# A change to a kernel

A Trainium2 kernel in Tile for eight cores. Each change is traced through the code before it is run; then its result is given, and at the end why.

## The inputs

From the reference program:

~~~python
D_MODEL = 1024
BATCH = 1
SEQ = 256
DEPTH = 2
N_META = 16
CHUNK = 128
PAD = CHUNK - N_META
EPS = 1e-6
CONV_A_WIDTH = D_MODEL
CONV_A_K = 3
SSD_HEAD_DIM = 64
SSD_HEADS = D_MODEL // SSD_HEAD_DIM
SSD_INNER = SSD_HEADS * SSD_HEAD_DIM
SSD_GROUPS = 4
SSD_STATE = 128
SSD_CONV_K = 4
SSD_CONV_DIM = SSD_INNER + 2 * SSD_GROUPS * SSD_STATE
RET_HEADS = 4
RET_QK_DIM = 256
RET_V_DIM = D_MODEL // RET_HEADS
RET_WIDTH = RET_HEADS * RET_V_DIM
ROPE_BASE = 10000.0
SB_HEADS = 8
SB_HEAD_DIM = D_MODEL // SB_HEADS
SB_WIDTH = SB_HEADS * SB_HEAD_DIM
N_BRANCH = 4
BRANCH_WIDTH = D_MODEL
D_FF = ((8 * D_MODEL // 3 + 255) // 256) * 256
IN_SIZES = (
    CONV_A_WIDTH, CONV_A_WIDTH, CONV_A_WIDTH,
    SSD_INNER, SSD_CONV_DIM, SSD_HEADS,
    RET_HEADS * RET_QK_DIM, RET_HEADS * RET_QK_DIM,
    RET_WIDTH, RET_WIDTH,
    SB_WIDTH, SB_WIDTH, SB_WIDTH,
    N_BRANCH * D_MODEL,
)
IN_WIDTH = sum(IN_SIZES)
IN_SPLITS = tuple(np.cumsum(IN_SIZES)[:-1].tolist())
def setup_float32(seed: int = 0) -> dict:
    key = jax.random.key(0)
    ks = jax.random.split(key, 18)
    f32 = jnp.float32
    def nrm(k, shape, scale):
        return jax.random.normal(k, shape, f32) * scale
    dt0 = jnp.exp(jax.random.uniform(ks[6], (DEPTH, SSD_HEADS), f32, math.log(1e-3), math.log(1e-1)))
    return {
        'x': nrm(ks[0], (BATCH, SEQ, D_MODEL), 1.0),
        'meta': nrm(ks[1], (N_META, D_MODEL), 1.0),
        'w_in': nrm(ks[2], (DEPTH, D_MODEL, IN_WIDTH), D_MODEL ** -0.5),
        'conv_a': nrm(ks[3], (DEPTH, CONV_A_K, CONV_A_WIDTH), CONV_A_K ** -0.5),
        'ssd_conv_w': nrm(ks[4], (DEPTH, SSD_CONV_K, SSD_CONV_DIM), SSD_CONV_K ** -0.5),
        'ssd_conv_b': nrm(ks[5], (DEPTH, SSD_CONV_DIM), 0.02),
        'ssd_dt_bias': dt0 + jnp.log(-jnp.expm1(-dt0)),
        'ssd_a_log': jnp.log(jax.random.uniform(ks[7], (DEPTH, SSD_HEADS), f32, 1.0, 16.0)),
        'ssd_d': 1.0 + nrm(ks[8], (DEPTH, SSD_HEADS), 0.1),
        'ssd_norm': 1.0 + nrm(ks[9], (DEPTH, SSD_INNER), 0.02),
        'w_branch': nrm(ks[10], (DEPTH, N_BRANCH, BRANCH_WIDTH, D_MODEL), BRANCH_WIDTH ** -0.5),
        'w_out': nrm(ks[11], (DEPTH, D_MODEL, D_MODEL), D_MODEL ** -0.5),
        'w_ffn_in': nrm(ks[12], (DEPTH, D_MODEL, 2 * D_FF), D_MODEL ** -0.5),
        'w_ffn_out': nrm(ks[13], (DEPTH, D_FF, D_MODEL), D_FF ** -0.5),
        'norm_mix_pre': 1.0 + nrm(ks[14], (DEPTH, D_MODEL), 0.02),
        'norm_mix_post': 1.0 + nrm(ks[15], (DEPTH, D_MODEL), 0.02),
        'norm_ffn_pre': 1.0 + nrm(ks[16], (DEPTH, D_MODEL), 0.02),
        'norm_ffn_post': 1.0 + nrm(ks[17], (DEPTH, D_MODEL), 0.02),
    }
def setup_float32(seed=0):
    import zlib
    import numpy as np
    out = dict(_drawn_inputs(seed))
    spreads = {}
    factors = {'ssd_norm': 3.81, 'norm_ffn_post': 3.22}
    for name, (base, spread) in spreads.items():
        noise = np.random.default_rng([zlib.crc32(name.encode()), seed]).standard_normal(out[name].shape)
        drawn = base * np.exp(spread * noise) if base else spread * noise
        out[name] = __import__('jax').numpy.asarray(drawn.astype(out[name].dtype))
    for name, factor in factors.items():
        out[name] = (out[name] * factor).astype(out[name].dtype)
    return out
def setup_inputs():
    return {k: jnp.asarray(v).astype(jnp.bfloat16) for k, v in setup_float32(0).items()}
~~~

## The kernel

This version passes the check below. Parts that the changes do not touch are left out, as marked.

~~~python
import math
import numpy as np
import ml_dtypes
import concourse.bass as bass
from concourse import mybir
from concourse.kernels.custom_comms.mesh import (
    tile_mesh_allgather_device,
    tile_mesh_alltoall_device,
)
BF = mybir.dt.bfloat16
F32 = mybir.dt.float32
AF = mybir.ActivationFunctionType
OP = mybir.AluOpType
# ... lines 14 to 16 left out
D = 1024
NT = 272
EPS = 1e-6
CHUNKS = [(0, 128), (128, 144)]
SBLK = [(0, 128), (128, 72), (200, 72)]
NL = 2
# ... lines 23 to 76 left out
def kernel(tc, ins, outs):
    nc = tc.nc
    V, S, P, PE = nc.vector, nc.scalar, nc.gpsimd, nc.tensor
    pid = nc.partition_id()
    pr = pid // 2
# ... lines 82 to 86 left out
    with ExitStack() as es:
        cp = es.enter_context(tc.sbuf_pool(name="cst", bufs=1))
        wp = es.enter_context(tc.sbuf_pool(name="wts", bufs=1))
        st = es.enter_context(tc.sbuf_pool(name="state", bufs=1))
        pp = es.enter_context(tc.psum_pool(name="ps", bufs=4))
        PB = {"pm": 3, "pf": 3, "pr": 1, "pd": 1}
        def PS(dt=F32, tag="pm"):
            return pp.tile([128, 512 if dt == F32 else 1024], dt, tag=tag, name=tag, bufs=PB[tag])
# ... lines 95 to 99 left out
        cb = cp.tile([128, big.shape[1]], BF, name="cb")
# ... lines 101 to 103 left out
        ident = C("ident")
# ... lines 105 to 136 left out
        alg = cp.tile([128, NL, 4], BF, name="alg")
# ... lines 138 to 145 left out
        W = [{} for _ in range(NL)]
        def kv(l):
            return ins["w_in"][l].rearrange("(k p) c -> p k c", p=128)
        par = pid % 2
# ... lines 150 to 152 left out
        def seg(l, dst, even, odd, width=256):
            weng[0].dma_start(out=dst, in_=kv(l)[:, :, bass.ds(pr * width + sel(even, odd), width)])
        weng = [nc.sync]
        def load(l, *keys):
            w = W[l]
            w1 = kv(l)
            for key in keys:
                if key in ("s1a", "s1b", "s1c", "s2a", "gt"):
                    w[key] = wp.tile([128, 8, 256 if key == "s1c" else 512], BF, tag=f"w{key}", name=f"w{key}{l}")
                if key == "s1a":
                    seg(l, w["s1a"][:, :, 0:256], ORQ, OA + 1024)
                    seg(l, w["s1a"][:, :, 256:512], ORK, OA + 2048)
                elif key == "s1b":
                    seg(l, w["s1b"][:, :, 0:256], ORV, OXBC)
                    for i, (ev, od) in enumerate([(OSV, OXBC + 1024), (OSV + 128, OXBC + 1536)]):
                        o = pr * 128 + epar * pr * 128 + sel(ev, od)
                        weng[0].dma_start(out=w["s1b"][:, :, 256 + i * 128 : 384 + i * 128], in_=w1[:, :, bass.ds(o, 128)])
                    w["dt"] = wp.tile([128, 8, 4], BF, name=f"wdt{l}")
                    seg(l, w["dt"][:, :, :], ODT, ODT, 4)
                elif key == "s2a":
                    seg(l, w["s2a"][:, :, 0:256], OSQ, OZ)
                    seg(l, w["s2a"][:, :, 256:512], OSK, OZ)
                elif key == "s1c":
                    seg(l, w["s1c"][:, :, :], ORG, OA)
                elif key == "gt":
                    for i in range(2):
                        seg(l, w["gt"][:, :, i * 256 : i * 256 + 256], OGT + (2 + i) * 1024, OGT + i * 1024)
                elif key == "br":
                    w["br"] = wp.tile([128, 2, 8, 256], BF, name=f"wbr{l}")
                    bv = ins["w_branch"][l].rearrange("n (k p) c -> n p k c", p=128)
                    for i in range(2):
                        weng[0].dma_start(out=w["br"][:, i, :, :], in_=bv[bass.ds(sel(2 + i, i), 1), :, :, :].rearrange("o p k c -> (o p) k c"))
# ... lines 185 to 187 left out
                elif key in ("fg", "fu"):
                    if key == "fg":
                        w["fi"] = wp.tile([128, 8, 2 * FF], BF, tag=f"wfi{l}", name=f"wfi{l}")
                    fv = ins["w_ffn_in"][l].rearrange("(k p) c -> p k c", p=128)
                    q = 0 if key == "fg" else FF
                    weng[0].dma_start(out=w["fi"][:, :, q : q + FF], in_=fv[:, :, bass.ds(pid * FF + 8 * q, FF)])
                elif key == "fo":
                    w["fo"] = wp.tile([128, 3, D], BF, tag="wfo", name=f"wfo{l}")
                    weng[0].dma_start(out=w["fo"][:, 0:2, :], in_=ins["w_ffn_out"][l, 0:256, :].rearrange("(k p) c -> p k c", p=128))
                    weng[0].dma_start(out=w["fo"][0:96, 2, :], in_=ins["w_ffn_out"][l, 256:352, :])
        load(0, "s1a", "s1b", "s2a", "s1c", "gt", "br", "out", "fg", "fu", "fo")
        nc.scalar.dma_start(out=cb[:, 256:], in_=big_d[:, 256:])
# ... lines 200 to 203 left out
        ptn = PS(BF)
        PE.transpose(ptn[:, 0:16], prow0[:, :], ident[0:16, 0:16])
        V.tensor_copy(out=prn[:], in_=ptn[:, 0:16])
        prm = cp.tile([128, 128], F32, name="prm")
        prmb = cp.tile([128, 128], BF, name="prmb")
        nega = cp.tile([128, NL, 4], F32, name="nega")
        dga = cp.tile([128, 6, 128], BF, name="dga")
        dgx = cp.tile([128, 8, 128], BF, name="dgx")
        dgc = cp.tile([128, 8, 128], BF, name="dgc")
        dgd = cp.tile([128, 2, 128], BF, name="dgd")
        def params1():
# ... lines 215 to 226 stand in the diff
            for c, (t0, T) in enumerate(CHUNKS):
                tw = T // 8
                ps = PS()
                ob = own(c)
                for m in range(8):
                    for j, i in enumerate(ob):
                        s0, n = SBLK[i]
                        PE.matmul(
                            ps[:, m * tw : m * tw + tw],
                            lhsT=xt[i][0:n, m * 128 : m * 128 + 128],
                            rhs=idp[0:n, bass.ds(pid * tw + 72 - (s0 - t0), tw)],
                            start=j == 0,
                            stop=j == len(ob) - 1,
                        )
                V.tensor_copy(out=h32[c][:].rearrange("p m w -> p (m w)"), in_=ps[:, 0:T])
        def diags(l):
            for dst, col in [(dgx, prmb[:, RX + l * 8 : RX + l * 8 + 8]), (dgc, prmb[:, RC + l * 8 : RC + l * 8 + 8]),
                             (dgd, dsk[:, l, :]), (dga, prmb[:, RA + l * 6 : RA + l * 6 + 6])]:
                k = dst.shape[1]
                V.tensor_tensor(
                    out=dst[:],
                    in0=ident.unsqueeze(1).to_broadcast([128, k, 128]),
                    in1=col.unsqueeze(2).to_broadcast([128, k, 128]),
                    op=OP.mult,
# ... lines 251 to 253 left out
        def rstd(out, ss, n):
            np_ = out.shape[0]
            S.activation(out, ss, AF.Ln, bias=epsb[0:np_, :], scale=1.0 / n)
            S.activation(out, out, AF.Exp, scale=-0.5)
        def sigm(out, ps, tag):
            n, w = ps.shape
            c = tp.tile([128, 432 if tag == "ff" else 288], F32, tag="sgc" + tag, name="sgc", bufs=1 if tag == "ff" else 2)
            ca = c[0:n, 0:w]
            V.tensor_scalar(out=ca, in0=ps, scalar1=-40.0, scalar2=None, op0=OP.max)
            S.activation(ca, ca, AF.Exp, scale=-1.0)
            S.activation(ca, ca, AF.Ln, bias=1.0)
            S.activation(out, ca if len(out.shape) == 2 else ca.rearrange("p (b t) -> p b t", b=out.shape[1]), AF.Exp, scale=-1.0)
        def projg(hg, w, cols, T, tag):
            ps = PS(tag=tag)
            for b, c0 in enumerate(cols):
                for k in range(8):
                    PE.matmul(ps[:, b * T : b * T + T], lhsT=w[:, k, c0 : c0 + 128], rhs=hg[:, :, k, :], start=k == 0, stop=k == 7)
# ... lines 271 to 273 left out
        def tokrows(c, k, s0, n):
            t0, T = CHUNKS[c]
            return hgt[c][:, k, s0 - t0 : s0 - t0 + n]
        def own(c):
            t0, T = CHUNKS[c]
            return [i for i, (s0, n) in enumerate(SBLK) if t0 <= s0 < t0 + T]
        def upto(c):
            t0, T = CHUNKS[c]
            return [i for i, (s0, n) in enumerate(SBLK) if s0 < t0 + T]
        h32, hgm, hgf = [], [], []
        hgt = [st.tile([128, 8, T], BF, name=f"hgt{c}") for c, (t0, T) in enumerate(CHUNKS)]
        for c, (t0, T) in enumerate(CHUNKS):
            tw = T // 8
            h32.append(st.tile([128, 8, tw], F32, name=f"h32_{c}"))
            hgm.append([st.tile([128, 8, 8, tw], BF, name=f"hgm{c}_{l}") for l in range(1)])
            hgf.append([st.tile([128, 8, 8, tw], BF, name=f"hgf{c}_{l}") for l in range(1)])
        def init_h(c):
            t0, T = CHUNKS[c]
            tw = T // 8
            for i in own(c):
                s0, n = SBLK[i]
                x = xt[i]
# ... lines 296 to 304 stand in the diff
                nr = n // tw
                V.tensor_tensor(
                    out=hgm[c][0][:, r0 : r0 + nr, :, :].rearrange("p r m w -> p m r w"),
                    in0=pt[:, 0 : 8 * n].rearrange("p (m r w) -> p m r w", m=8, w=tw),
# ... lines 309 to 315 stand in the diff
        sbv = [st.tile([128, 256], BF, name=f"sbv{i}") for i in range(3)]
        ua = st.tile([128, 2, 2 + NT], BF, name="ua")
        xbp = st.tile([128, 4, 4 + NT], BF, name="xbp")
        xc = qkr
        sbq = xbp[:, 0:2, 4:]
        sbk = xbp[:, 2:4, 4:]
        xdt = vc
        acol = st.tile([128, 3, 4], F32, name="acol")
        nacol = st.tile([128, 3, 4], F32, name="nacol")
        ahl = st.tile([128, 3, 2, 4], BF, name="ahl")
        gsx = st.tile([128, 2, 144], BF, name="gsx")
        gsg = st.tile([128, 4, 144], BF, name="gsg")
        V.memset(ua[:, :, 0:2], 0.0)
        V.memset(xbp[:, :, 0:4], 0.0)
        V.memset(ahl[:], 0.0)
        ysend = [st.tile([128, 4, T], BF, name=f"ys{c}") for c, (t0, T) in enumerate(CHUNKS)]
        yrecv = [st.tile([128, 8, 4 * T], BF, name=f"yr{c}") for c, (t0, T) in enumerate(CHUNKS)]
        snd = [st.tile([128, 8, T], BF, name=f"snd{c}") for c, (t0, T) in enumerate(CHUNKS)]
        rcv = [st.tile([128, 8, T], BF, name=f"rcv{c}") for c, (t0, T) in enumerate(CHUNKS)]
        hnp = [st.tile([128, 8, T // 8], BF, name=f"hnp{c}") for c, (t0, T) in enumerate(CHUNKS)]
# ... lines 336 to 351 stand in the diff
                yield
            yield from g
        def slow(n, g):
            for _ in g:
                for _ in range(n):
                    yield
        def chain(*gs):
            for g in gs:
                yield from g
                yield
        def w2(ap, T):
            return ap.rearrange("p (b t) -> p b t", t=T)
        def group_rstd(sq, T, n, tag):
            ps = PS(tag=tag)
            for i in range(2):
                PE.matmul(ps[:, 0:T], lhsT=C("ones"), rhs=sq[:, i, :], start=i == 0, stop=i == 1)
            r = tp.tile([128, 144], F32, tag="grs", name="grs")
            rstd(r[:, 0:T], ps[:, 0:T], n)
            return r
        def silu_g(hg, w, cols, out, T, tag):
            ps = yield from projg(hg, w, cols, T, tag)
            W2 = 2 * T
            sg = tp.tile([128, 288], BF, tag="slu" + tag, name="slu")
            sigm(sg[:, 0:W2], ps[:, 0:W2], tag)
            V.tensor_tensor(out=out, in0=w2(ps[:, 0:W2], T), in1=w2(sg[:, 0:W2], T), op=OP.mult)
        def e_qk(l, c, hg):
            t0, T = CHUNKS[c]
            X = tp.tile([128, 4, 144], BF, tag="q4", name="rX", bufs=3)
            for g, cols in enumerate([(0, 256), (128, 384)]):
                ps = yield from projg(hg, W[l]["s1a"], cols, T, "pm")
                S.copy(X[:, 2 * g : 2 * g + 2, 0:T], w2(ps[:, 0 : 2 * T], T))
                yield
            A = tp.tile([128, 4, 144], BF, tag="q4", name="rA", bufs=3)
            B = tp.tile([128, 4, 144], BF, tag="q4", name="rB", bufs=3)
            cs = C("cos")[:, t0 : t0 + T].unsqueeze(1).to_broadcast([128, 4, T])
            sn = C("sin")[:, t0 : t0 + T].unsqueeze(1).to_broadcast([128, 4, T])
            V.tensor_tensor(out=A[:, :, 0:T], in0=X[:, :, 0:T], in1=cs, op=OP.mult)
            V.tensor_tensor(out=B[:, :, 0:T], in0=X[:, :, 0:T], in1=sn, op=OP.mult)
            V.tensor_tensor(out=qkr[:, 0:2, t0 : t0 + T], in0=A[:, 0:2, 0:T], in1=B[:, 2:4, 0:T], op=OP.subtract)
            V.tensor_tensor(out=qkr[:, 2:4, t0 : t0 + T], in0=A[:, 2:4, 0:T], in1=B[:, 0:2, 0:T], op=OP.add)
        def e_v(l, c, hg):
            for i in own(c):
                s0, n = SBLK[i]
                ps = PS()
                for k in range(8):
                    PE.matmul(ps[0:n, :], lhsT=tokrows(c, k, s0, n), rhs=W[l]["s1b"][:, k, :], start=k == 0, stop=k == 7)
                    if k == 3:
                        yield
                sm = tp.tile([128, 1], F32, tag="vsm", name="vsm")
                junk = tp.tile([128, 256], BF, tag="vjk", name="vjk")
                S.activation(junk[0:n, :], ps[0:n, 0:256], AF.Copy, accum_out=sm[0:n, :])
                V.tensor_scalar(out=sm[0:n, :], in0=sm[0:n, :], scalar1=-1.0 / 256, scalar2=None, op0=OP.mult)
                V.tensor_scalar(out=vc[i][0:n, :], in0=ps[0:n, 0:256], scalar1=sm[0:n, :], scalar2=None, op0=OP.add)
                V.tensor_copy(out=sbv[i][0:n, :], in_=ps[0:n, 256:512])
                yield
        def e_sq(l, c, hg):
            t0, T = CHUNKS[c]
            ps = yield from projg(hg, W[l]["s2a"], (0, 128), T, "pm")
            S.activation(sbq[:, :, t0 : t0 + T], w2(ps[:, 0 : 2 * T], T), AF.Copy, scale=128.0 ** -0.5)
            yield
            ps = yield from projg(hg, W[l]["s2a"], (256, 384), T, "pm")
            V.tensor_copy(out=sbk[:, :, t0 : t0 + T], in_=w2(ps[:, 0 : 2 * T], T))
        def e_ret(l, c):
# ... lines 415 to 444 left out
            sq = tp.tile([128, 2, 144], BF, tag="gsq", name="gsq")
# ... lines 446 to 456 left out
        def e_stick(l, c):
# ... lines 458 to 480 left out
            for q, (i, n, s0, a, tw, sp) in enumerate(sps):
                pc = PS()
                for h in range(2):
                    o = h * tw
                    PE.matmul(pc[0:n, o : o + tw], lhsT=sbk[:, h, s0 : s0 + n], rhs=sbq[:, h, a : a + tw], start=True, stop=False)
                    if s0 >= t0:
                        PE.matmul(pc[0:n, o : o + n], lhsT=ident[0:n, 0:n], rhs=C("negmask")[0:n, 0:n], start=False, stop=False)
                    for (i2, n2, s2, a2, tw2, sp2) in sps[:q]:
                        PE.matmul(
                            pc[0:n, o + a2 - a : o + a2 - a + tw2], lhsT=C("neg1")[0:n2, 0:n], rhs=sp2[0:n2, h * tw2 : h * tw2 + tw2], start=False, stop=False
                        )
                    PE.matmul(pc[0:n, o : o + tw], lhsT=C("negtri")[0:n, 0:n], rhs=sp[0:n, o : o + tw], start=False, stop=True)
                wt = tp.tile([128, 288], BF, tag=f"swt{i}", name="swt", bufs=1)
                S.activation(wt[0:n, 0 : 2 * tw], pc[0:n, 0 : 2 * tw], AF.Exp)
                out.append((i, n, a, tw, wt))
                yield
            po = PS()
            lst = out[::-1]
            for h in range(2):
                for j, (i, n, a, tw, wt) in enumerate(lst):
                    PE.matmul(
# ... lines 502 to 507 left out
            V.tensor_copy(out=ysend[c][:, 2:4, :], in_=w2(po[:, 0 : 2 * T], T))
        def o_xbc(l, c, hg):
            t0, T = CHUNKS[c]
            for g in range(2):
                ps = yield from projg(hg, W[l]["s1b"], (g * 256, g * 256 + 128), T, "pm")
                S.copy(xbp[:, 2 * g : 2 * g + 2, 4 + t0 : 4 + t0 + T], w2(ps[:, 0 : 2 * T], T))
# ... lines 514 to 519 left out
            for g in range(2):
                pv = PS()
                for i in range(2):
                    o = pv[:, i * T : i * T + T]
                    bi = RB + g * 4 + l * 2 + i
                    PE.matmul(o, lhsT=prow[:, :], rhs=ident[:, bi : bi + 1].to_broadcast([128, T]), start=True, stop=False)
                    for k in range(4):
                        PE.matmul(
# ... lines 528 to 533 left out
                sg = tp.tile([128, 288], BF, tag="xsg", name="xsg")
                sigm(sg[:, 0 : 2 * T], pv[:, 0 : 2 * T], "pm")
                V.tensor_tensor(out=xc[:, 2 * g : 2 * g + 2, t0 : t0 + T], in0=w2(pv[:, 0 : 2 * T], T), in1=w2(sg[:, 0 : 2 * T], T), op=OP.mult)
                yield
        dt_ = st.tile([128, 2, 4], F32, name="dt_")
        def o_dt(l, c, hg):
            t0, T = CHUNKS[c]
            ob = own(c)
            pd = PS()
            for j, i in enumerate(ob):
# ... lines 544 to 549 stand in the diff
            d3 = dt_[0:n, 0:nb, :]
            x3 = dtx[0:n, 0:nb, :]
            V.tensor_tensor(
                out=x3,
                in0=pd[0:n, 0 : nb * 4].rearrange("p (b h) -> p b h", h=4),
                in1=dtb[0:n, l, :].unsqueeze(1).to_broadcast([n, nb, 4]),
                op=OP.add,
            )
            V.tensor_scalar(out=d3, in0=x3, scalar1=40.0, scalar2=None, op0=OP.min)
            S.activation(d3, d3, AF.Exp)
            S.activation(d3, d3, AF.Ln, bias=1.0)
            V.tensor_tensor(out=d3, in0=d3, in1=x3, op=OP.max)
            V.tensor_tensor(out=x3, in0=d3, in1=nega[0:n, l, :].unsqueeze(1).to_broadcast([n, nb, 4]), op=OP.mult)
# ... lines 563 to 566 left out
            pa = PS()
            up_ = upto(c)
            for i in up_:
# ... lines 570 to 575 left out
                for j, m in srcs:
                    nj = SBLK[j][1]
                    for hl in range(2):
                        PE.matmul(
# ... lines 580 to 587 left out
                if s0 < t0:
                    V.tensor_scalar(out=nacol[0:n, i, :], in0=pa[0:n, i * 4 : i * 4 + 4], scalar1=-1.0, scalar2=None, op0=OP.mult)
        def o_xdt(l, c):
            for j, i in enumerate(own(c)):
                s0, n = SBLK[i]
                pt = PS(BF)
                for b in range(2):
                    PE.transpose(pt[0:n, b * 128 : b * 128 + 128], xc[:, b, s0 : s0 + n], ident)
                V.tensor_tensor(
                    out=xdt[i][0:n, :].rearrange("p (h q) -> p h q", h=4),
                    in0=pt[0:n, 0:256].rearrange("p (h q) -> p h q", h=4),
                    in1=dt_[0:n, j, :].unsqueeze(2).to_broadcast([n, 4, 64]),
                    op=OP.mult,
                )
                yield
        def o_cx(l, c, hg):
            t0, T = CHUNKS[c]
            pc = yield from projg(hg, W[l]["s1a"], (0, 128), T, "pm")
            cc = tp.tile([128, 288], F32, tag="spc0", name="acc", bufs=1)
            S.copy(cc[:, 0 : 2 * T], pc[:, 0 : 2 * T])
            yield
            px = yield from projg(hg, W[l]["s1a"], (256, 384), T, "pm")
            V.tensor_tensor(out=ua[:, :, 2 + t0 : 2 + t0 + T], in0=w2(cc[:, 0 : 2 * T], T), in1=w2(px[:, 0 : 2 * T], T), op=OP.mult)
        def o_b(l, c, hg):
            t0, T = CHUNKS[c]
            pb = yield from projg(hg, W[l]["s1c"], (0, 128), T, "pf")
            bb = tp.tile([128, 288], F32, tag="spc1", name="abb", bufs=1)
            S.copy(bb[:, 0 : 2 * T], pb[:, 0 : 2 * T])
            yield
            ps = PS(tag="pf")
            for i in range(2):
                for k in range(3):
                    PE.matmul(ps[:, i * T : i * T + T], lhsT=dga[:, k * 2 + i, :], rhs=ua[:, i, t0 + k : t0 + k + T], start=k == 0, stop=k == 2)
            V.tensor_tensor(out=ysend[c][:, 0:2, :], in0=w2(bb[:, 0 : 2 * T], T), in1=w2(ps[:, 0 : 2 * T], T), op=OP.mult)
        def o_ssd(l, c):
# ... lines 623 to 685 left out
            py = PS()
            for h in range(4):
                e, q0 = h // 2, (h % 2) * 64
                for j, (i, n, s0, a, tw, m) in enumerate(cbm):
                    PE.matmul(
# ... lines 691 to 696 left out
                PE.matmul(py[q0 : q0 + 64, e * T : e * T + T], lhsT=dgd[:, e, q0 : q0 + 64], rhs=xc[:, e, t0 : t0 + T], start=False, stop=True)
            y2 = tp.tile([128, 2, 144], BF, tag="ryg", name="ryg")
            V.tensor_tensor(out=y2[:, :, 0:T], in0=w2(py[:, 0 : 2 * T], T), in1=gsx[:, :, 0:T], op=OP.mult)
            sq = tp.tile([128, 2, 144], BF, tag="gsq", name="gsq")
            S.activation(sq[:, :, 0:T], y2[:, :, 0:T], AF.Square)
            yield
            r = group_rstd(sq[:, :, 0:T], T, 256, "pm")
            for e in range(2):
                rn = RN + l * 2 + e
                V.scalar_tensor_tensor(
                    out=ysend[c][:, 2 + e, :], in0=y2[:, e, 0:T], scalar=prm[:, rn : rn + 1], in1=r[:, 0:T], op0=OP.mult, op1=OP.mult
                )
        def silu_s(l, c, hg, key):
            t0, T = CHUNKS[c]
            yield from silu_g(hg, W[l][key], (0, 128), gsx[:, :, 0:T], T, "pf")
        def gates(l, c, hg, halves=(0, 1)):
            t0, T = CHUNKS[c]
            for m in halves:
                ps = yield from projg(hg, W[l]["gt"], (m * 128, 256 + m * 128), T, "pf")
                sigm(gsg[:, 2 * m : 2 * m + 2, 0:T], ps[:, 0 : 2 * T], "pf")
                yield
        mg = st.tile([128, 2, 144], BF, name="mg")
        def upmix(l, c, m):
            t0, T = CHUNKS[c]
            w = W[l]
            for par in arms():
                ps = PS()
                for s in range(2):
                    for k in range(8):
                        o = (2 * s + k % 2) * T
                        PE.matmul(
                            ps[:, s * T : s * T + T],
                            lhsT=w["br"][:, s, k, m * 128 : m * 128 + 128],
                            rhs=yrecv[c][:, 2 * (k // 2) + par, o : o + T],
                            start=k == 0,
                            stop=k == 7,
                        )
                p0 = tp.tile([128, 2, 144], F32, tag="up", name="up")
                V.tensor_tensor(out=p0[:, :, 0:T], in0=w2(ps[:, 0 : 2 * T], T), in1=gsg[:, 2 * m : 2 * m + 2, 0:T], op=OP.mult)
                V.tensor_tensor(out=mg[:, m, 0:T], in0=p0[:, 0, 0:T], in1=p0[:, 1, 0:T], op=OP.add)
        def mixout(l, c):
            T = CHUNKS[c][1]
            return spread(c, W[l]["out"], [128, 128], lambda j: mg[:, j, 0:T], "pm")
        fgs = st.tile([128, 432], BF, name="fgs")
        def ffn_gate(l, c):
            T = CHUNKS[c][1]
            pg = yield from projg(hgf[c][0], W[l]["fi"], (0, 128, 256), T, "pf")
# ... lines 744 to 763 stand in the diff
            per = 512 // T
            m = 0
            sv = snd[c][:].rearrange("p s (m w) -> p m s w", m=8)
            q = 0
            while m < 8:
                g = min(per, 8 - m)
                ps = PS(tag=tag)
                for b in range(g):
                    for j, n in enumerate(rows):
                        PE.matmul(
                            ps[:, b * T : b * T + T],
                            lhsT=w[0:n, j, (m + b) * 128 : (m + b) * 128 + 128],
                            rhs=rhs(j),
                            start=j == 0,
                            stop=j == len(rows) - 1,
                        )
                o = sv[:, m : m + g, :, :]
                i_ = ps[:, 0 : g * T].rearrange("p (g s w) -> p g s w", g=g, s=8)
                if q % 2 == 0:
                    V.tensor_copy(out=o, in_=i_)
                else:
                    S.copy(o, i_)
# ... lines 786 to 792 stand in the diff
            for r in range(8):
                PE.matmul(ps[:, 0:T], lhsT=ident, rhs=rcv[c][:, r, :], start=r == 0, stop=r == 7)
            sq = tp.tile([128, 144], BF, tag="nsq", name="nsq")
            S.activation(sq[:, 0:T], ps[:, 0:T], AF.Square)
            mw = tp.tile([128, 8, 18], F32, tag="nmw", name="nmw")
            V.tensor_tensor(
                out=mw[:, :, 0:tw],
                in0=ps[:, 0:T].rearrange("p (m w) -> p m w", m=8),
                in1=nrow(which, l).unsqueeze(2).to_broadcast([128, 8, tw]),
                op=OP.mult,
            )
            yield
            def stat(sq):
# ... lines 806 to 811 stand in the diff
            r1 = stat(sq)
            V.tensor_tensor(out=mw[:, :, 0:tw], in0=mw[:, :, 0:tw], in1=r1, op=OP.mult)
            V.tensor_tensor(out=h32[c][:], in0=h32[c][:], in1=mw[:, :, 0:tw], op=OP.add)
            if last:
                return
            nw = nrow(2, l) if which == 1 else prn[:, 8 * (l + 1) : 8 * (l + 2)]
            sq2 = tp.tile([128, 144], BF, tag="nsq", name="nsq")
            S.activation(sq2[:, 0:T].rearrange("p (m w) -> p m w", m=8), h32[c][:], AF.Square)
            hw = tp.tile([128, 8, 18], F32, tag="nmw", name="nmw")
            V.tensor_tensor(out=hw[:, :, 0:tw], in0=h32[c][:], in1=nw.unsqueeze(2).to_broadcast([128, 8, tw]), op=OP.mult)
            yield
            r2 = stat(sq2)
            V.tensor_tensor(out=hnp[c][:], in0=hw[:, :, 0:tw], in1=r2, op=OP.mult)
        def gather(dst, src):
            tile_mesh_allgather_device(tc, dst, src, "R p f -> S p R f", replica_groups=G8)
        def a2a(c):
            tile_mesh_alltoall_device(tc, rcv[c][:], snd[c][:], "R p S f -> S p R f", replica_groups=G8)
        def gather_h(dst, c):
            gather(dst[c][0][:].rearrange("p r m w -> p r (m w)"), hnp[c][:].rearrange("p m w -> p (m w)"))
        def gather_y(c):
            gather(yrecv[c][:], ysend[c][:].rearrange("p b t -> p (b t)"))
        def arms():
            for arm in tc.SwitchCoreId(ENG, n=128, alike=ALIKE):
                yield arm.logical % 2
        def finish_out(c):
            t0, T = CHUNKS[c]
            tw = T // 8
            hob = tp.tile([128, 8, tw], BF, name=f"hob{c}")
            V.tensor_copy(out=hob[:], in_=h32[c][:])
            g = 4 * tw
            pt = PS(BF)
            for hf in range(2):
                PE.transpose(pt[0:g, hf * 128 : hf * 128 + 128], hob[:, hf * 4 : hf * 4 + 4, :].rearrange("p m w -> p (m w)"), ident)
            ot = tp.tile([g, 256], BF, name=f"ot{c}", tag=f"ot{c}", bufs=1)
            V.tensor_copy(out=ot[:], in_=pt[0:g, 0:256])
            og = st.tile([g, 8, 256], BF, name=f"og{c}")
            gather(og[:], ot[:])
            r0 = 1 if c == 0 else 0
            o0 = 0 if c == 0 else 112
            for mm in range(4):
                dst = outs[0][0, o0 : o0 + (8 - r0) * tw, :].rearrange("(r w) (h m d) -> m w r h d", w=tw, h=2, m=4)[mm]
                for hf in range(2):
                    eng = nc.sync if (mm + hf) % 2 == 0 else nc.scalar
# ... lines 855 to 955 stand in the diff
~~~

## The check

Each version is built for the chip and then run in the instruction-level simulator with its race detector on. The run must end, and the outputs must be finite and agree with the reference within bounds. A version can fail by a data race, a semaphore race, a deadlock, NaN or inf, wrong values, a read of memory that it has not written, or a refusal by the build. The simulator fills memory that was never written with NaN and refuses most reads of bytes that still belong to an earlier tile. Tile gives a tile its slot at its first write; tiles of one tag take their slots in the order in which the code first writes them, while other ready work may be reordered; a deadlock over slots is found when the kernel is built.

## Change 1, to the kernel above

~~~diff
--- before.py
+++ after.py
@@ -215,12 +215,11 @@
             ptp = PS(BF)
             PE.transpose(ptp[:, 0:128], prow[:, :], ident)
             V.tensor_copy(out=prmb[:], in_=ptp[:, 0:128])
-            S.activation(nega[:], alg[:], AF.Exp)
-            V.tensor_scalar(out=nega[:], in0=nega[:], scalar1=-1.0, scalar2=None, op0=OP.mult)
         def params2():
             ptp = PS(BF)
             PE.transpose(ptp[:, 0:128], prow2[:, :], ident)
             V.tensor_copy(out=prm[:], in_=ptp[:, 0:128])
+        def own_h():
             idp = cp.tile([128, 240], BF, name="idp")
             V.memset(idp[:], 0.0)
             V.tensor_copy(out=idp[:, 72:200], in_=ident)
@@ -296,9 +295,11 @@
                 ss = cp.tile([128, 1], F32, name=f"xss{i}")
                 xn = xnt[i % 2]
                 S.activation(xn[0:n, :], x[0:n, :], AF.Square, accum_out=ss[0:n, :])
+                yield
                 rstd(ss[0:n, :], ss[0:n, :], D)
                 V.tensor_scalar(out=xn[0:n, :], in0=x[0:n, :], scalar1=ss[0:n, :], scalar2=None, op0=OP.mult)
-                pt = PS(BF)
+                yield
+                pt = PS(BF, "pr")
                 for m in range(8):
                     PE.transpose(pt[:, m * n : m * n + n], xn[0:n, m * 128 : m * 128 + 128], ident[0:n, 0:n])
                 r0 = (s0 - t0) // tw
@@ -309,7 +310,9 @@
                     in1=prn[:, 0:8].unsqueeze(2).unsqueeze(3).to_broadcast([128, 8, nr, tw]),
                     op=OP.mult,
                 )
-        init_h(0)
+                yield
+        for _ in init_h(0):
+            pass
         tp = es.enter_context(tc.sbuf_pool(name="tmp", bufs=2, reuse_waits="tile"))
         qkr = st.tile([128, 4, NT], BF, name="qkr")
         vc = [st.tile([128, 256], BF, name=f"vc{i}") for i in range(3)]
@@ -336,16 +339,22 @@
         NCH = range(len(CHUNKS))
         ENG = [ET.PE, ET.DVE, ET.Activation]
         pd = PS(tag="pd")
-        def warm(n):
+        def warm(n, t):
             for _ in range(n):
-                PE.matmul(pd[:, :], lhsT=ident, rhs=cb[:, 0:512], start=True, stop=True)
+                PE.matmul(pd[:, 0 : t.shape[1]], lhsT=ident, rhs=t, start=True, stop=True)
         def drain(*gens):
             gens = [g for g in gens if g is not None]
+            def nm(g):
+                n = g.__name__
+                while g is not None and hasattr(g, "gi_yieldfrom"):
+                    if g.__name__ not in ("chain","lead","slow","part_a2","projg","silu_g"): n = g.__name__
+                    g = g.gi_yieldfrom
+                return n
             while gens:
                 for g in list(gens):
-                    try:
-                        next(g)
-                    except StopIteration:
+                    with nc.named_scope("ST_" + nm(g)):
+                        r_ = next(g, "END")
+                    if r_ == "END":
                         gens.remove(g)
         def lead(n, g):
             for _ in range(n):
@@ -544,6 +553,9 @@
                 s0, n = SBLK[i]
                 for k in range(8):
                     PE.matmul(pd[0:n, j * 4 : j * 4 + 4], lhsT=tokrows(c, k, s0, n), rhs=W[l]["dt"][:, k, :], start=k == 0, stop=k == 7)
+            if l == 0 and c == 0:
+                S.activation(nega[:], alg[:], AF.Exp)
+                V.tensor_scalar(out=nega[:], in0=nega[:], scalar1=-1.0, scalar2=None, op0=OP.mult)
             n = SBLK[ob[0]][1]
             nb = len(ob)
             dtx = tp.tile([128, 2, 4], F32, tag="dtx", name="dtx")
@@ -744,20 +756,24 @@
             sg = tp.tile([128, 432], BF, tag="fsg", name="fsg", bufs=1)
             sigm(sg[:, 0 : 3 * T], pg[:, 0 : 3 * T], "ff")
             V.tensor_tensor(out=fgs[:, 0 : 3 * T], in0=pg[:, 0 : 3 * T], in1=sg[:, 0 : 3 * T], op=OP.mult)
+        fst = st.tile([128, 3, 144], BF, name="fst")
+        V.memset(fst[:], 0.0)
         def ffn_up(l, c):
             T = CHUNKS[c][1]
             hg = hgf[c][0]
             w = W[l]
-            f = tp.tile([128, 3, 144], BF, tag="f", name="f", bufs=1)
             pu = PS(tag="pf")
             for b, n in enumerate([128, 128, 96]):
                 for k in range(8):
                     PE.matmul(
                         pu[0:n, b * T : b * T + T], lhsT=w["fi"][:, k, FF + b * 128 : FF + b * 128 + n], rhs=hg[:, :, k, :], start=k == 0, stop=k == 7
                     )
-                V.tensor_tensor(out=f[0:n, b, 0:T], in0=pu[0:n, b * T : b * T + T], in1=fgs[0:n, b * T : b * T + T], op=OP.mult)
-                yield
-            yield from spread(c, w["fo"], [128, 128, 96], lambda j: f[0 : [128, 128, 96][j], j, 0:T], "pf")
+                yield
+            V.tensor_tensor(out=fst[:, 0:2, 0:T], in0=w2(pu[:, 0 : 2 * T], T), in1=w2(fgs[:, 0 : 2 * T], T), op=OP.mult)
+            V.tensor_tensor(out=fst[0:96, 2, 0:T], in0=pu[0:96, 2 * T : 3 * T], in1=fgs[0:96, 2 * T : 3 * T], op=OP.mult)
+        def ffn_out(l, c):
+            T = CHUNKS[c][1]
+            return spread(c, W[l]["fo"], [128, 128, 96], lambda j: fst[0 : [128, 128, 96][j], j, 0:T], "pf")
         def spread(c, w, rows, rhs, tag):
             t0, T = CHUNKS[c]
             tw = T // 8
@@ -786,7 +802,7 @@
                 q += 1
                 m += g
                 yield
-        def resid(l, c, which, last):
+        def resid(l, c, which, last, heat=0):
             t0, T = CHUNKS[c]
             tw = T // 8
             ps = PS(tag="pr")
@@ -806,6 +822,7 @@
                 p2 = PS(tag="pr")
                 for m in range(8):
                     PE.matmul(p2[:, 0:tw], lhsT=C("ones"), rhs=sq[:, m * tw : m * tw + tw], start=m == 0, stop=m == 7)
+                warm(heat, sq[:, 0:T])
                 r = tp.tile([128, 18], F32, tag="nrs", name="nrs")
                 rstd(r[:, 0:tw], p2[:, 0:tw], D)
                 return r[:, 0:tw].unsqueeze(1).to_broadcast([128, 8, tw])
@@ -855,101 +872,104 @@
                     eng.dma_start(out=dst[:, :, hf, :], in_=og[mm * tw : mm * tw + tw, r0:, hf * 128 : hf * 128 + 128])
         def hgt_copy(c):
             V.tensor_copy(out=hgt[c][:].rearrange("p m (r w) -> p r m w", r=8), in_=hgm[c][0][:])
-        def part_a1(l, c, par):
-            hg = hgm[c][0]
-            hgt_copy(c)
-            return chain(e_qk(l, c, hg), e_v(l, c, hg)) if par == 0 else chain(o_cx(l, c, hg), o_xbc(l, c, hg))
-        def part_a2(l, c, par, fg):
-            hg = hgm[c][0]
-            if par == 0:
-                yield from e_sq(l, c, hg)
-                yield
-                gens = [silu_s(l, c, hg, "s1c"), e_stick(l, c), lead(3, e_ret(l, c)), lead(3, fg)]
-            else:
-                yield from chain(o_dt(l, c, hg), o_xdt(l, c))
-                gens = [chain(silu_s(l, c, hg, "s2a"), o_b(l, c, hg)), lead(1, o_ssd(l, c)), lead(3, fg)]
+        def held(g, n):
+            next(g)
+            yield
+            for _ in range(n):
+                yield
+            yield from g
+        def merged(*gens):
+            gens = list(gens)
             while gens:
                 for g in list(gens):
                     if next(g, 0) == 0:
                         gens.remove(g)
                     else:
                         yield
-        for l in range(NL):
-            for c in NCH:
-                o = 1 - c
-                lo = l if c == 1 else l - 1
-                other = lo >= 0
-                last = other and lo == NL - 1
-                hg = hgm[c][0]
-                if l == 0 and c == 0:
-                    warm(8)
-                    for par in arms():
-                        drain(part_a1(l, c, par))
-                    init_h(1)
-                    params2()
-                    for par in arms():
-                        drain(part_a2(l, c, par, gates(l, c, hg)))
-                    gather_y(c)
-                    load(1, "br")
-                    for par in arms():
-                        drain(part_a1(0, 1, par))
-                    upmix(l, c, 0)
-                    upmix(l, c, 1)
-                    drain(mixout(l, c))
-                    a2a(c)
-                    load(1, "out", "s1a")
-                    hgt_done = True
-                    for par in arms():
-                        r1 = resid(0, 0, 1, False)
-                        if par == 0:
-                            drain(chain(e_sq(0, 1, hgm[1][0]), silu_s(0, 1, hgm[1][0], "s1c")), lead(3, r1))
-                        else:
-                            drain(chain(o_dt(0, 1, hgm[1][0]), o_xdt(0, 1), silu_s(0, 1, hgm[1][0], "s2a")), lead(3, r1))
-                    gather_h(hgf, 0)
-                    load(1, "s1b")
-                    for par in arms():
-                        fg = lead(3, ffn_gate(0, 0))
-                        if par == 0:
-                            drain(e_stick(0, 1), lead(1, e_ret(0, 1)), fg)
-                        else:
-                            drain(o_ssd(0, 1), o_b(0, 1, hgm[1][0]), fg)
-                    gather_y(1)
-                    load(1, "s2a", "s1c")
-                    continue
-                if l == 1:
-                    for par in arms():
-                        drain(part_a1(l, c, par), lead(4, resid(lo, o, 1, False)))
-                    gather_h(hgf, o)
-                    if c == 0:
-                        load(1, "fu")
-                    for par in arms():
-                        drain(part_a2(l, c, par, ffn_gate(lo, o)))
-                    gather_y(c)
-                drain(ffn_up(lo, o), gates(l, c, hg))
-                a2a(o)
-                if l == 1 and c == 0:
-                    load(1, "fo")
-                if l == 0:
-                    load(1, "gt")
-                r2 = resid(lo, o, 3, last)
-                upmix(l, c, 0)
-                upmix(l, c, 1)
-                drain(mixout(l, c), r2)
-                if not last:
-                    gather_h(hgm, o)
-                a2a(c)
-                if last:
-                    finish_out(o)
-                else:
-                    warm(6)
-                if l == 0:
-                    load(1, "fg")
-        warm(8)
-        for _ in resid(1, 1, 1, False):
-            warm(3)
+        def part_a1(l, c, par):
+            hg = hgm[c][0]
+            hgt_copy(c)
+            if par == 0:
+                return chain(e_qk(l, c, hg), e_v(l, c, hg))
+            return chain(o_cx(l, c, hg), merged(o_xbc(l, c, hg), lead(2, held(o_dt(l, c, hg), 4))))
+        def part_a2(l, c, par, fg):
+            hg = hgm[c][0]
+            if par == 0:
+                yield from e_sq(l, c, hg)
+                yield
+                yield from merged(silu_s(l, c, hg, "s1c"), e_stick(l, c), lead(3, e_ret(l, c)), lead(3, fg))
+            else:
+                yield from o_xdt(l, c)
+                yield from merged(chain(silu_s(l, c, hg, "s2a"), o_b(l, c, hg)), lead(1, o_ssd(l, c)), lead(3, fg))
+        H0, H1 = hgm[0][0], hgm[1][0]
+        for par in arms():
+            drain(part_a1(0, 0, par))
+        params2()
+        for par in arms():
+            drain(part_a2(0, 0, par, gates(0, 0, H0)), lead(2, init_h(1)))
+        gather_y(0)
+        load(1, "br")
+        for par in arms():
+            drain(part_a1(0, 1, par))
+        upmix(0, 0, 0)
+        upmix(0, 0, 1)
+        drain(mixout(0, 0))
+        a2a(0)
+        own_h()
+        load(1, "out", "s1a")
+        for par in arms():
+            r1 = resid(0, 0, 1, False)
+            if par == 0:
+                drain(chain(e_sq(0, 1, H1), silu_s(0, 1, H1, "s1c")), lead(3, r1))
+            else:
+                drain(chain(o_xdt(0, 1), silu_s(0, 1, H1, "s2a")), lead(3, r1))
+        gather_h(hgf, 0)
+        load(1, "s1b")
+        for par in arms():
+            fg = lead(3, chain(ffn_gate(0, 0), ffn_up(0, 0)))
+            if par == 0:
+                drain(e_stick(0, 1), lead(1, e_ret(0, 1)), fg)
+            else:
+                drain(o_ssd(0, 1), o_b(0, 1, H1), fg)
+        gather_y(1)
+        load(1, "s2a", "s1c")
+        for l, c in [(0, 1), (1, 0), (1, 1)]:
+            o = 1 - c
+            lo = l if c == 1 else l - 1
+            last = l == NL - 1 and c == 1
+            hg = hgm[c][0]
+            if l == 1:
+                for par in arms():
+                    drain(part_a1(l, c, par), lead(4, resid(lo, o, 1, False)))
+                gather_h(hgf, o)
+                if c == 0:
+                    load(1, "fu")
+                for par in arms():
+                    drain(part_a2(l, c, par, chain(ffn_gate(lo, o), ffn_up(lo, o))))
+                gather_y(c)
+            drain(ffn_out(lo, o))
+            a2a(o)
+            if l == 1 and c == 0:
+                load(1, "fo")
+            if l == 0:
+                load(1, "gt")
+            drain(gates(l, c, hg))
+            r2 = resid(lo, o, 3, last, 6)
+            upmix(l, c, 0)
+            upmix(l, c, 1)
+            drain(mixout(l, c), r2)
+            if not last:
+                gather_h(hgm, o)
+                warm(12, hnp[o][:].rearrange("p m w -> p (m w)"))
+            a2a(c)
+            if l == 0:
+                load(1, "fg")
+        drain(resid(1, 1, 1, False, 10))
         gather_h(hgf, 1)
-        warm(8)
+        warm(20, hnp[1][:].rearrange("p m w -> p (m w)"))
         drain(chain(ffn_gate(1, 1), ffn_up(1, 1)))
+        drain(ffn_out(1, 1))
         a2a(1)
+        finish_out(0)
         drain(resid(1, 1, 3, True))
         finish_out(1)
~~~

### Trace

1. The hunks, in order.
 - `params1` loses the two lines that fill `nega` (constant pool).
 - `params2` is split: the `idp`/`h32` part becomes `own_h`.
 - `init_h` becomes a generator; its `pt` moves from tag "pm" to "pr".
 - `warm(n, t)` takes its moving operand; `drain` gets `nm` and `named_scope`.
 - `o_dt` fills `nega` at l=0, c=0.
 - `ffn_up` writes a persistent `fst` [128,3,144]; `ffn_out` is split off.
 - `resid` gets `heat`, and `stat` calls `warm(heat, sq[:, 0:T])`.
 - The main sequence is rewritten: `o_dt` joins `part_a1`, `init_h(1)` goes into arms, `ffn_up` goes into arms, `load(1, "gt")` precedes `gates`, and `finish_out(0)` comes last.

2. `nega`. Is every read after the write? The only printed reads are in `o_dt`: `in1=nega[0:n, l, :]...`. The write under `if l == 0 and c == 0` covers `nega[:]`, both layers, and precedes that read in the same call. The first `o_dt` is in `part_a1(0, 0, 1)`; later calls come from the same odd cores. Exp runs on ScalarE and the multiply on VectorE, both in `ENG`. Closed.

3. `own_h`. It writes `h32[0]` and `h32[1]` from `xt` and `idp`. The first user of `h32` is `resid(0, 0, 1, False)`, in the arms right after `own_h()`. `idp` is written by memset and copy in the same function. The allocation of `xt` is left out; `load(1, "br")` now precedes the reads of `xt`, but its tile has its own name `wbr1` and no shared tag. No printed line overwrites `xt` before `own_h` reads it. Closed on the printed lines.

4. `init_h`. For c=0 it is run to the end by `for _ in init_h(0): pass`. For c=1, `own(1)` is blocks 1 and 2 with n=72, tw=18, nr=4, r0=0 and 4: rows 0..7 of `hgm[1][0]` are all filled. `pt` takes 8*72=576 bf16 columns, 1152 bytes of a 2 KiB bank. Both arms trace it, so every core fills its own `hgm[1][0]`, and `drain` exhausts it before `part_a1(0, 1, par)` copies it into `hgt[1]`.

5. Can tag "pr" with one slot block? `pt` is first written after the second yield, then read by the VectorE multiply with no yield between. No printed `resid` runs in that drain. The bodies of `e_ret` and `o_ssd` are partly left out; even if one held a "pr" tile, `init_h` feeds nothing back to it, so no cycle follows.

6. `ss = cp.tile(..., name=f"xss{i}")` is now made once per arm, so names `xss1` and `xss2` occur twice in a pool with bufs=1. Does the second wait for something later than itself? The first arm's accesses end with the scaling of `xn`, inside that arm. The second follows it in code order, so reuse points backwards. If each had its own place, growth would be tiny.

7. `drain`. `next(g, "END")` returns None for every bare yield, so a generator is removed only at its end. `nm` follows `gi_yieldfrom` only while the attribute exists. `mixout` and `ffn_out` return the `spread` generator, which has `__name__`. `merged` compares with 0, and None is not 0. Closed as Python; `named_scope` itself is not printed.

8. `held(o_dt, 4)` calls `next(g)` first, which needs at least one yield in `o_dt`. The printed part shows none, and lines 563 to 566 and 580 to 587 are left out; the earlier `chain(o_dt(...), o_xdt(...))` iterates over its result, which requires a generator. It pauses somewhere in the hidden lines unless it yields only by some untaken path; nothing printed suggests that.

9. Order of `o_dt` against its neighbours. It reads `hgt[c]` through `tokrows`, and `hgt_copy(c)` precedes it. `dt_` is one buffer for both chunks: written in a1(0,0), read by `o_xdt(0,0)` in a2(0,0), rewritten in a1(0,1), read by `o_xdt(0,1)`. `o_ssd(0,0)` lies in a2(0,0), before a1(0,1); `o_ssd(0,1)` lies before a1(1,0). Values in `acol`/`nacol` are therefore used before they change.

10. "pm" slots in a1, odd arm: `o_xbc` holds one tile (`ps` or `pv`), `o_dt` holds `pd` and later `pa`. `pd` has its last printed read before `pa` exists. At most two or so are live out of three. `resid` uses "pr". No wait on a younger tile.

11. `ffn_up`. `pu` holds 3T ≤ 432 fp32 columns in one bank; the three groups run one after another on disjoint columns, so clearing bits at a later `start` harms no finished sum. The reads come after all: `fst[:, 0:2, 0:T]` from rows 0..127 and `fst[0:96, 2, 0:T]` from rows 0..95, which the third group wrote. Each multiply has one PSUM and one SBUF input; the Trainium skill's PSUM page allows one PSUM tensor input for VectorE. "pf" in the odd arm: one tile of the FFN stream and one of `o_b`, of three.

12. `fst` across steps. `ffn_up(0,0)` is in the arms before `gather_y(1)`, and `ffn_out(0,0)` reads it in trip (0,1). Trip (1,0): `ffn_up(0,1)`, T=144, then `ffn_out(0,1)`. Trip (1,1): `ffn_up(1,0)`, T=128, then `ffn_out(1,0)`. Tail: `ffn_up(1,1)`, `ffn_out(1,1)`. Every write has its reader before the next write. Space: 864 bytes replace the old `f` of 864.

13. `load(1, "gt")` in trip (0,1) now precedes `drain(gates(0, 1, H1))`, which reads `W[0]["gt"]`. Both tiles have tag "wgt" in a pool with bufs=1. Is this a slot deadlock? The new tile gets its slot at its first write, the DMA, when the old tile's last reader, a `gates` matmul, is done. `gates` needs `hgm[1][0]`, "pf" slots and `gsg`; none comes from that DMA. Both stand in the same straight stretch: the next arms are in `upmix`. The DMA is simply not ready and the matmuls are other ready work that may go ahead. The dictionary keys are per layer, so `gates` still names the old tile. Dependency one way only; closed.

14. Other loads. `s1a`: last layer-0 use in a1(0,1), loaded after. `s1b` likewise. `s1c`: last use `o_b(0, 1, H1)`, loaded after. `s2a`: `silu_s(0,1)`, loaded after. `fo`: `ffn_out(0,1)` in trip (1,0), loaded after it. "fu" lands before its use in trip (1,1).

15. `warm`. The operand is `sq[:, 0:T]`, bf16 and written by the Square just before, or `hnp[...]` flattened to T columns. `hnp[0]` is written by `resid(0,0,3,...)`, `hnp[1]` by `resid(0,1,3,...)` and by `resid(1,1,1,...)`, each before its `warm`. For (1,1) `last` skips it. At most 144 columns go to `pd`, which nothing reads and which has its own tag. Legal on TensorE, and in order there.

16. `finish_out(0)` after `a2a(1)`. `h32[0]` was last changed by `resid(1,0,3,True)` in trip (1,1); nothing later writes it. All cores issue collectives in the same order outside arms, so the added distance changes no pairing.

17. Weighing. No fault was reached. The riskiest new access is the load into "wgt" ahead of the `gates` reads; it closes because `gates` does not depend on that load and no arm boundary lies between them. Next come the duplicated `xss` tiles in arms and the hidden yield in `o_dt`. The forecast is that the version passes.

Verdict before the run: it passes the check (chance of passing: 75 in 100).

### Result

The version passed the check.

## Why change 1 passed

A near version read memory that it had not written, or went out of bounds:

~~~text
concourse.bass_interp.WorkerFailure: Worker process crashed during simulation: 2 (exit code 1), 4 (exit code 1), 6 (exit code 1), 8 (exit code 1)
Worker 2 raised RuntimeError: Attempt to read data for sbuf tensor nega_182 (id: 29) accessed memory that's uninitialized
(The other workers' errors are in this exception's `raised`, and on stderr.)
~~~

From that version to this one:

~~~diff
--- before.py
+++ after.py
@@ -216,6 +216,4 @@
             PE.transpose(ptp[:, 0:128], prow[:, :], ident)
             V.tensor_copy(out=prmb[:], in_=ptp[:, 0:128])
-            S.activation(nega[:], alg[:], AF.Exp)
-            V.tensor_scalar(out=nega[:], in0=nega[:], scalar1=-1.0, scalar2=None, op0=OP.mult)
         def params2():
             ptp = PS(BF)
@@ -556,4 +554,7 @@
                 for k in range(8):
                     PE.matmul(pd[0:n, j * 4 : j * 4 + 4], lhsT=tokrows(c, k, s0, n), rhs=W[l]["dt"][:, k, :], start=k == 0, stop=k == 7)
+            if l == 0 and c == 0:
+                S.activation(nega[:], alg[:], AF.Exp)
+                V.tensor_scalar(out=nega[:], in0=nega[:], scalar1=-1.0, scalar2=None, op0=OP.mult)
             n = SBLK[ob[0]][1]
             nb = len(ob)
~~~

The change could most easily have broken at `nega`. The old lines in `params1` that filled it are gone, and `o_dt` still reads it: `in1=nega[0:n, l, :].unsqueeze(1).to_broadcast([n, nb, 4])`.

What keeps it right is the block under `if l == 0 and c == 0:` in `o_dt`. It writes all of `nega[:]`, both layers, from `alg`, and it stands before that read in the same call. The first `o_dt` is the one in `part_a1(0, 0, par)` on the `par` = 1 side, and later calls come from the same side, so every core that reads `nega` has filled it. Tile then orders the VectorE multiply after the ScalarE Exp by the tile accesses.

The near version shows the read without a preceding write: "sbuf tensor nega_182 ... accessed memory that's uninitialized". Its diff to this version does nothing but move the two `nega` lines from `params1` into `o_dt`. Workers 2, 4, 6 and 8 fail, four of the eight, which fits a reader that only one arm parity runs. So in the near version `params1` had not filled `nega` on those cores when it was read, and the only printed reader after the fill is `o_dt`; the call of `params1` is not printed, so where it stood is left open. The rule, that a version can fail by a read of memory that it has not written, comes from the check and the message.

On a chip. No chip run of this version is shown, and a pass in the simulator leaves that open.

The trace in hindsight. The forecast was right. Step 2 decided it: it found the moved write, the first reader and the arm that runs it.

Step 8 rested on left-out lines of `o_dt` for the yield that `held` needs; the pass settles that `next(g)` found one. Step 6 left the twice-named `xss1` and `xss2` open, and the build accepted them. The "wgt" load ahead of the `gates` reads, which step 13 closed by argument, built without a slot deadlock. Step 7's unprinted `named_scope` also works.

Recounted: 8*72 = 576 bf16 columns are 1152 bytes; 3*144 = 432 fp32 columns are 1728 of 2048 bytes; `fst` takes 3*144*2 = 864 bytes. Step 1 is wrong in one detail: `finish_out(0)` does not come last, since `drain(resid(1, 1, 3, True))` and `finish_out(1)` follow it; step 16 places it rightly after `a2a(1)`.

To carry over. When a change moves the lines that fill a constant tile, find the first read on every arm and check that the new write runs before it on each core that reads, and covers every layer index read later.
